# Layer-1 PEER u tiles pre-transposed into DRAM during the layer-0 v phase, and a merged 512-column hi product in layer 1

A Trainium2 kernel in Tile, reviewed for correctness before it was run.

## The reference

~~~python
import math
import jax
import jax.numpy as jnp
from jax import lax
import numpy as np
D_MODEL = 1024
BATCH = 1
SEQ = 256
DEPTH = 2
N_MIXERS = 2
N_CONV_LAYERS = (DEPTH + 1) // 2
N_ATTN_LAYERS = DEPTH // 2
CONV_WIDTH = 3
N_HEADS = 16
HEAD_DIM = D_MODEL // N_HEADS
MOBA_BLOCK = 256
MOBA_TOPK = 3
Q_CHUNK = 64
ROPE_THETA = 10000.0
PEER_HEADS = 8
PEER_NKEYS = 128
PEER_EXPERTS = PEER_NKEYS * PEER_NKEYS
PEER_QDIM = 128
PEER_HALF = PEER_QDIM // 2
PEER_TOPK = 16
PEER_CHUNK = 128
RMS_EPS = 1e-6
kernel_name = "hybrid_shortconv_moba_peer"
def rms_norm(x, g):
    xf = x.astype(jnp.float32)
    y = xf * lax.rsqrt(jnp.mean(xf * xf, axis=-1, keepdims=True) + RMS_EPS)
    return (y * g.astype(jnp.float32)).astype(x.dtype)
def short_conv_mixer(h, w_in, conv_w, w_out):
    bcz = h @ w_in
    b_gate, c_gate, z = jnp.split(bcz, 3, axis=-1)
    u = c_gate * z
    u_conv = lax.conv_general_dilated(
        u, conv_w[:, None, :].astype(u.dtype), window_strides=(1,),
        padding=[(CONV_WIDTH - 1, 0)], dimension_numbers=('NWC', 'WIO', 'NWC'),
        feature_group_count=D_MODEL)
    return (b_gate * u_conv) @ w_out
def rope(x, positions):
    half = HEAD_DIM // 2
    inv = ROPE_THETA ** (-jnp.arange(half, dtype=jnp.float32) / half)
    ang = positions.astype(jnp.float32)[:, None] * inv[None, :]
    cos, sin = jnp.cos(ang), jnp.sin(ang)
    xf = x.astype(jnp.float32)
    x1, x2 = xf[..., :half], xf[..., half:]
    return jnp.concatenate([x1 * cos - x2 * sin, x2 * cos + x1 * sin], axis=-1).astype(x.dtype)
def moba_mixer(h, w_qkv, w_o):
    B, S, _ = h.shape
    qkv = (h @ w_qkv).reshape(B, S, 3, N_HEADS, HEAD_DIM)
    q = jnp.transpose(qkv[:, :, 0], (0, 2, 1, 3))
    k = jnp.transpose(qkv[:, :, 1], (0, 2, 1, 3))
    v = jnp.transpose(qkv[:, :, 2], (0, 2, 1, 3))
    pos = jnp.arange(S)
    q = rope(q, pos)
    k = rope(k, pos)
    nb = -(-S // MOBA_BLOCK)
    pad = nb * MOBA_BLOCK - S
    k_blk = jnp.pad(k, ((0, 0), (0, 0), (0, pad), (0, 0))).reshape(B, N_HEADS, nb, MOBA_BLOCK, HEAD_DIM)
    v_blk = jnp.pad(v, ((0, 0), (0, 0), (0, pad), (0, 0))).reshape(B, N_HEADS, nb, MOBA_BLOCK, HEAD_DIM)
    k_mean = jnp.mean(k_blk.astype(jnp.float32), axis=3)
    n_sel = min(MOBA_TOPK, nb)
    nc = S // Q_CHUNK
    q_c = q.reshape(B, N_HEADS, nc, Q_CHUNK, HEAD_DIM)
    scale = HEAD_DIM ** -0.5
    head_ix = jnp.arange(N_HEADS)[:, None, None]
    blk_ids = jnp.arange(nb)
    def chunk(idx):
        b = idx // nc
        c = idx % nc
        qb = q_c[b, :, c]
        kb = k_blk[b]
        vb = v_blk[b]
        j = (c * Q_CHUNK) // MOBA_BLOCK
        q_pos = c * Q_CHUNK + jnp.arange(Q_CHUNK)
        gate = jnp.einsum('hqd,hnd->hqn', qb.astype(jnp.float32), k_mean[b])
        gate = jnp.where((blk_ids < j)[None, None, :], gate, -jnp.inf)
        _, sel = lax.top_k(gate, n_sel)
        sel_valid = sel < j
        k_sel = kb[head_ix, sel]
        v_sel = vb[head_ix, sel]
        s_sel = jnp.einsum('hqd,hqntd->hqnt', qb, k_sel, preferred_element_type=jnp.float32) * scale
        s_sel = jnp.where(sel_valid[..., None], s_sel, -jnp.inf).reshape(N_HEADS, Q_CHUNK, n_sel * MOBA_BLOCK)
        k_own = lax.dynamic_index_in_dim(kb, j, axis=1, keepdims=False)
        v_own = lax.dynamic_index_in_dim(vb, j, axis=1, keepdims=False)
        s_own = jnp.einsum('hqd,htd->hqt', qb, k_own, preferred_element_type=jnp.float32) * scale
        k_pos = j * MOBA_BLOCK + jnp.arange(MOBA_BLOCK)
        s_own = jnp.where((k_pos[None, :] <= q_pos[:, None])[None], s_own, -jnp.inf)
        p = jax.nn.softmax(jnp.concatenate([s_sel, s_own], axis=-1), axis=-1).astype(vb.dtype)
        p_sel = p[..., :n_sel * MOBA_BLOCK].reshape(N_HEADS, Q_CHUNK, n_sel, MOBA_BLOCK)
        p_own = p[..., n_sel * MOBA_BLOCK:]
        return (jnp.einsum('hqnt,hqntd->hqd', p_sel, v_sel)
                + jnp.einsum('hqt,htd->hqd', p_own, v_own))
    out = lax.map(chunk, jnp.arange(B * nc))
    out = out.reshape(B, nc, N_HEADS, Q_CHUNK, HEAD_DIM).transpose(0, 1, 3, 2, 4)
    out = out.reshape(B, S, N_HEADS * HEAD_DIM)
    return out @ w_o
def peer_ffn(h, w_q, sub_k1, sub_k2, u_emb, v_emb):
    B, S, D = h.shape
    T = B * S
    xs = h.reshape(T // PEER_CHUNK, PEER_CHUNK, D)
    def chunk(xc):
        q = (xc @ w_q).reshape(PEER_CHUNK, PEER_HEADS, 2, PEER_HALF).astype(jnp.float32)
        s1 = jnp.einsum('thd,nd->thn', q[:, :, 0], sub_k1.astype(jnp.float32))
        s2 = jnp.einsum('thd,nd->thn', q[:, :, 1], sub_k2.astype(jnp.float32))
        v1, i1 = lax.top_k(s1, PEER_TOPK)
        v2, i2 = lax.top_k(s2, PEER_TOPK)
        cand = (v1[..., :, None] + v2[..., None, :]).reshape(PEER_CHUNK, PEER_HEADS, PEER_TOPK * PEER_TOPK)
        cidx = (i1[..., :, None] * PEER_NKEYS + i2[..., None, :]).reshape(PEER_CHUNK, PEER_HEADS, PEER_TOPK * PEER_TOPK)
        top_s, top_pos = lax.top_k(cand, PEER_TOPK)
        e_idx = jnp.take_along_axis(cidx, top_pos, axis=-1)
        g = jax.nn.softmax(top_s, axis=-1)
        u = u_emb[e_idx]
        a = jax.nn.gelu(jnp.einsum('td,thkd->thk', xc, u, preferred_element_type=jnp.float32), approximate=False)
        w = (g * a).astype(xc.dtype)
        return jnp.einsum('thk,thkd->td', w, v_emb[e_idx])
    return lax.map(chunk, xs).reshape(B, S, D)
def setup_inputs(seed: int = 0) -> dict:
    key = jax.random.key(seed)
    ks = jax.random.split(key, 16)
    D = D_MODEL
    f32 = jnp.float32
    x = jax.random.normal(ks[0], (BATCH, SEQ, D), f32)
    norm_mix = 1.0 + 0.01 * jax.random.normal(ks[1], (DEPTH, D), f32)
    norm_ffn = 1.0 + 0.01 * jax.random.normal(ks[2], (DEPTH, D), f32)
    conv_w_in = jax.random.normal(ks[3], (N_CONV_LAYERS, D, 3 * D), f32) * D ** -0.5
    conv_w = jax.random.normal(ks[4], (N_CONV_LAYERS, CONV_WIDTH, D), f32) * 0.5
    conv_w_out = jax.random.normal(ks[5], (N_CONV_LAYERS, D, D), f32) * D ** -0.5
    attn_w_qkv = jax.random.normal(ks[6], (N_ATTN_LAYERS, D, 3 * N_HEADS * HEAD_DIM), f32) * D ** -0.5
    attn_w_o = jax.random.normal(ks[7], (N_ATTN_LAYERS, N_HEADS * HEAD_DIM, D), f32) * (N_HEADS * HEAD_DIM) ** -0.5
    peer_w_q = jax.random.normal(ks[8], (DEPTH, D, PEER_HEADS * PEER_QDIM), f32) * D ** -0.5
    peer_k1 = jax.random.normal(ks[9], (DEPTH, PEER_NKEYS, PEER_HALF), f32) * PEER_HALF ** -0.5
    peer_k2 = jax.random.normal(ks[10], (DEPTH, PEER_NKEYS, PEER_HALF), f32) * PEER_HALF ** -0.5
    peer_u = jax.random.normal(ks[11], (DEPTH, PEER_EXPERTS, D), f32) * D ** -0.5
    peer_v = jax.random.normal(ks[12], (DEPTH, PEER_EXPERTS, D), f32) * D ** -0.5
    norm_final = 1.0 + 0.01 * jax.random.normal(ks[13], (D,), f32)
    return {"x": x, "norm_mix": norm_mix, "norm_ffn": norm_ffn,
            "conv_w_in": conv_w_in, "conv_w": conv_w, "conv_w_out": conv_w_out,
            "attn_w_qkv": attn_w_qkv, "attn_w_o": attn_w_o,
            "peer_w_q": peer_w_q, "peer_k1": peer_k1, "peer_k2": peer_k2,
            "peer_u": peer_u, "peer_v": peer_v, "norm_final": norm_final}
def reference(x, norm_mix, norm_ffn, conv_w_in, conv_w, conv_w_out, attn_w_qkv, attn_w_o,
              peer_w_q, peer_k1, peer_k2, peer_u, peer_v, norm_final):
    for i in range(DEPTH):
        hn = rms_norm(x, norm_mix[i])
        j = i // N_MIXERS
        if i % N_MIXERS == 0:
            x = x + short_conv_mixer(hn, conv_w_in[j], conv_w[j], conv_w_out[j])
        else:
            x = x + moba_mixer(hn, attn_w_qkv[j], attn_w_o[j])
        x = x + peer_ffn(rms_norm(x, norm_ffn[i]), peer_w_q[i], peer_k1[i], peer_k2[i], peer_u[i], peer_v[i])
    return rms_norm(x, norm_final)
_drawn_inputs = setup_inputs
def setup_inputs(seed=0):
    import zlib
    import numpy as np
    out = dict(_drawn_inputs(seed))
    spreads = {}
    factors = {'norm_mix': 4.686,
     'norm_ffn': 32.795,
     'peer_w_q': 3.505,
     'peer_k1': 3.56,
     'peer_k2': 3.546,
     'peer_u': 3.867,
     'peer_v': 3.494,
     'norm_final': 30.22}
    for name, (base, spread) in spreads.items():
        noise = np.random.default_rng([zlib.crc32(name.encode()), seed]).standard_normal(out[name].shape)
        drawn = base * np.exp(spread * noise) if base else spread * noise
        out[name] = jnp.asarray(drawn.astype(out[name].dtype))
    for name, factor in factors.items():
        out[name] = (out[name] * factor).astype(out[name].dtype)
    return out
~~~

## The kernel before

This version passed the check below.

Parts that the change does not touch are left out, as marked.

~~~python
from collections import deque
from contextlib import ExitStack
import numpy as np
import concourse.bass as bass
import concourse.tile as tile
from concourse import mybir
from concourse._compat import with_exitstack
F32 = mybir.dt.float32
F32R = mybir.dt.float32r
F16 = mybir.dt.float16
BF16 = mybir.dt.bfloat16
I32 = mybir.dt.int32
U32 = mybir.dt.uint32
AF = mybir.ActivationFunctionType
OP = mybir.AluOpType
AX = mybir.AxisListType
PSUM = bass.MemoryType.PSUM
T = 256
D = 1024
H = 8
NK = 128
TOPK = 16
AH = 16
HD = 64
EPS = 1e-6
GSC = 32768.0
NEG = -1.0e30
TOK = 8
WARM = 22
BUDGET = 1.7
RELIEF = (38, 41, 54, 57)
HEADS = ((0, 0), (0, 1), (1, 0), (0, 2), (0, 3), (1, 1), (1, 2), (1, 3))
@with_exitstack
def trunk_kernel(ctx: ExitStack, tc, x, norm_mix, norm_ffn, conv_w_in, conv_w, conv_w_out,
                 attn_w_qkv, attn_w_o, peer_w_q, peer_k1, peer_k2, peer_u, peer_v, norm_final,
                 rope_cos, rope_sin, out):
    nc = tc.nc
    pe, dve, act, pool, sp = nc.tensor, nc.vector, nc.scalar, nc.gpsimd, nc.sync
    sb = ctx.enter_context(tc.tile_pool(name="sb", bufs=1))
    ps = ctx.enter_context(tc.tile_pool(name="ps", bufs=1, space=PSUM))
    dr = ctx.enter_context(tc.tile_pool(name="dr", bufs=1, space=bass.MemoryType.DRAM))
    ctx.enter_context(tc.manual_schedule())
    big = sb.tile([128, 128 * 256], F32, name="big")
    A = big.rearrange("p (k t) -> p k t", t=256)
    RAW = [sb.tile([128, 1024], F32, name=f"raw{i}") for i in range(3)]
    TR = [sb.tile([128, 8, 128], F32, name=f"tr{i}") for i in range(3)]
    HI = [sb.tile([128, 1024], F32R, name=f"hi{i}") for i in range(3)]
    LO = [sb.tile([128, 1024], F32R, name=f"lo{i}") for i in range(3)]
    XH = sb.tile([128, 8, 256], F32R, name="xh")
    XL = sb.tile([128, 8, 256], F32R, name="xl")
    xbuf = sb.tile([128, 2560], F32, name="xbuf")
    xo = xbuf[:, 0:2 * D]
    psum = ps.tile([128, 4096], F32, name="psum")
    B = [psum[:, i * 512:i * 512 + 512] for i in range(8)]
    x_dram = dr.tile([128, 2 * D], F32, name="x_dram")
    XT = [xo[:, i * D:i * D + D] for i in range(2)]
    iota_t = sb.tile([128, 64, 2], F16, name="iota_t")
    xh16 = xbuf.bitcast(F16)
    HOT = [xh16[:, i * 2560:i * 2560 + 1536].rearrange("p (b k t) -> p b k t", b=TOK // 2, t=2) for i in range(2)]
    OHG = [xh16[:, i * 2560 + 1536:i * 2560 + 2560].rearrange("p (a b k t) -> p a b k t", a=2, b=TOK // 2, t=2)
           for i in range(2)]
    eT = [sb.tile([128, T // TOK, TOK // 2, 3, 2], F16, name=f"eT{i}") for i in range(2)]
    gT2 = sb.tile([128, T // TOK, 2, TOK // 2, 2], F16, name="gT2")
    ident = sb.tile([128, 128], F32, name="ident")
    cwT = sb.tile([128, 3, 8], F32, name="cwT")
    ssq = sb.tile([128, 4], F32, name="ssq")
    var = sb.tile([128, 2], F32, name="var")
    rstd = sb.tile([128, 2], F32, name="rstd")
    newt = sb.tile([128, 2], F32, name="newt")
    part = sb.tile([128, 2], F32, name="part")
    one = sb.tile([128, 1], F32, name="one")
    idle = sb.tile([128, 1], F32, name="idle")
    def scratch(off, n):
        return big[:, off:off + n]
    def wap(w, row0, ncols, c0, b):
        return [bass.AP(tensor=w.tensor, offset=w.offset + (row0 + 32 * b + 256 * q) * ncols + c0,
                        ap=[[ncols, 32], [1, 1024]]) for q in range(4)]
    def nap(w, row0, ncols=1024):
        return bass.AP(tensor=w.tensor, offset=w.offset + row0 * ncols, ap=[[ncols, 128], [1, 1024]])
    items = []
    for g in (1, 2, 0):
        for b in range(8):
            items.append(("w", wap(conv_w_in, 0, 3 * D, g * D, b)))
    for c in range(8):
        items.append(("w", nap(conv_w_out, c * 128)))
    def peer_items(l):
        for g, b in HEADS:
            items.append(("q", (l, g, b)))
        for k in range(NK):
            items.append(("u", (l * NK + k) * NK))
        for k in range(NK):
            items.append(("w", nap(peer_v, (l * NK + k) * NK)))
    peer_items(0)
    for g in range(3):
        for b in range(8):
            items.append(("w", wap(attn_w_qkv, 0, 3 * D, g * D, b)))
    for c in range(8):
        items.append(("w", nap(attn_w_o, c * 128)))
    peer_items(1)
    NI = len(items)
    on_pool, on_dve, halved = set(range(3)), set(), {0}
    hi_dve = set()
    state = {"dma": 0, "tr": 0, "split": 0, "use": 0}
    def is_u(n):
        return items[n][0] == "u"
    def released(n):
        return n < 0 or n < state["split"] or (is_u(n) and n < state["tr"])
    def issue():
        while state["dma"] < NI and released(state["dma"] - 3):
            n = state["dma"]
            r = RAW[n % 3]
            if is_u(n):
                e0 = items[n][1]
                for q in (0, 2, 1, 3):
                    sp.dma_start(r[32 * q:32 * q + 32].rearrange("p (g m) -> p g m", m=256),
                                 bass.AP(tensor=peer_u.tensor, offset=peer_u.offset + e0 * D + q * 256,
                                         ap=[[D, 32], [32 * D, 4], [1, 256]]))
            elif items[n][0] == "q":
                l, g, b = items[n][1]
                for q in (0, 2, 1, 3):
                    sp.dma_start(r[32 * q:32 * q + 32].rearrange("p (b c) -> p b c", c=512),
                                 bass.AP(tensor=peer_w_q.tensor,
                                         offset=peer_w_q.offset + (l * D + 256 * q + 64 * b) * D + g * 512,
                                         ap=[[D, 32], [32 * D, 2], [1, 512]]))
            elif isinstance(items[n][1], list):
                for q in (0, 2, 1, 3):
                    sp.dma_start(r[32 * q:32 * q + 32], items[n][1][q])
            else:
                sp.dma_start(r, items[n][1])
            state["dma"] += 1
    def turn_to(n):
        while state["tr"] <= min(n, NI - 1):
            m = state["tr"]
            if is_u(m):
                dve.transpose(TR[m % 3].rearrange("p b (g i) -> p g b i", g=4),
                              RAW[m % 3].rearrange("p (g m) -> p g m", m=256))
            state["tr"] += 1
            issue()
    def split_to(n):
        while state["split"] <= min(n, NI - 1):
            m = state["split"]
            if is_u(m):
                turn_to(m)
            src = TR[m % 3].rearrange("p b e -> p (b e)") if is_u(m) else RAW[m % 3]
            if m in hi_dve:
                dve.tensor_copy(HI[m % 3], src)
            else:
                act.activation(HI[m % 3], src, AF.Copy)
            eng = pool if (is_u(m) or m in on_pool) and m not in on_dve else dve
            k = 2 if eng is pool and m in halved else 1
            for h in range(k):
                c = slice(1024 // k * h, 1024 // k * h + 1024 // k)
                eng.tensor_sub(LO[m % 3][:, c], src[:, c], HI[m % 3][:, c])
            state["split"] += 1
            issue()
    side = deque()
    credit = [0.0]
    def run_side(budget):
        credit[0] += budget
        while side:
            c, f, g = side[0]
            if f is None:
                side.popleft()
                credit[0] = 0.0
                return
            if state["use"] < g:
                credit[0] = min(credit[0], 0.0)
                return
            if c > credit[0]:
                return
            side.popleft()
            credit[0] -= c
            f()
        credit[0] = 0.0
    def drain_side(left=0):
        while len(side) > left:
            c, f, g = side.popleft()
            assert state["use"] >= g
            if f:
                f()
        credit[0] = 0.0
    def pause(n=1):
        for _ in range(n):
            side.append((0.0, None, 0))
    def add(c, f, *a, gate=0, **k):
        side.append((c, lambda: f(*a, **k), gate))
    def prefetch(n):
        turn_to(n + 3)
        split_to(n + 2)
    def next_item(mm, budget=0.0, ahead=True):
        n = state["use"]
        split_to(n)
        if ahead:
            prefetch(n)
        mm(HI[n % 3], LO[n % 3])
        state.pop("rest", lambda: None)()
        state["use"] += 1
        run_side(budget)
    def next_group(mms, after=None, budget=0.0):
        n, m = state["use"], len(mms)
        split_to(n + m - 1)
        if m < 3:
            prefetch(n)
        else:
            turn_to(n + 3)
        for j in range(4):
# ... lines 207 to 217 left out
    GN = scratch(D, D)
    lo4, hi4 = B[0:4], B[4:8]
    def load_x(i, h):
        c = slice(h * 512, h * 512 + 512)
        sp.dma_start(x_in[:, i * D + h * 512:i * D + h * 512 + 512], x[0, i * 128:(i + 1) * 128, c])
    def load_gain(w, l):
        act.dma_start(GN, bass.AP(tensor=w.tensor, offset=w.offset + l * D, ap=[[0, 128], [1, D]]))
    def turn_gain(gb):
        for h in range(2):
            act.activation(gb[h].rearrange("p (c q j) -> p q c j", q=4, j=32),
                           GN.rearrange("p (q c j) -> p q c j", q=4, j=32)[:, :, 4 * h:4 * h + 4], AF.Copy, scale=-0.5)
    def spread_gain(gb):
        for h in range(2):
            pe.matmul(gb[h], half_row, GN[0:1].rearrange("p (q c j) -> p c q j", q=4, j=32)[:, 4 * h:4 * h + 4],
                      start=True, stop=True)
    for i in range(2):
        for h in range(2):
            load_x(i, h)
        if i == 0:
            sp.dma_start(GN[0:1], norm_mix[0:1])
    issue()
    cwr = scratch(16384, 128)
    sp.dma_start(cwr[0:24], conv_w[0].rearrange("k (c p) -> (k c) p", p=128))
    jp = scratch(7 * D, 128).bitcast(I32)
    pool.iota(jp, pattern=[[1, 128]], base=0, channel_multiplier=-1)
# ... lines 243 to 248 left out
    def warm(n):
        for _ in range(n):
            pe.matmul(B[0][:, 0:256], i16[:, 0:128], i16, start=True, stop=True)
    warm(WARM)
    spread_gain(hi4[2:4])
    def load_keys(l):
        kk = scratch(28416, 128)
        act.dma_start(kk[:, 0:64], peer_k1[l])
        act.dma_start(kk[:, 64:128], peer_k2[l])
        return kk
    def late_consts():
        pool.iota(iota_t, pattern=[[1, 64], [0, 2]], base=0, channel_multiplier=0,
                  allow_small_or_imprecise_dtypes=True)
        def turned():
            pe.transpose(B[7][:, 32:56], cwr[0:24], ident[0:24, 0:24])
# ... lines 264 to 315 left out
    def norm_in():
# ... lines 317 to 339 left out
        split_to(1)
        def rest():
            turned(0, 1)
            first(0, 1)
# ... lines 344 to 379 left out
    def mm_wstat(banks, b):
        def f(hi, lo):
            passes = ((hi, XH), (lo, XH), (hi, XL))
            order = [(c, p) for p in range(3) for c in range(8)]
# ... lines 384 to 390 left out
    def mm_tok(banks, sh, sl, first, last):
        def f(hi, lo):
            passes = ((sh, hi), (sl, hi), (sh, lo))
            order = [(j, p) for j in range(4) for p in (0, 1)] + [(j, 2) for j in range(4)]
# ... lines 395 to 401 left out
    def mm_bank(banks, sh, sl, first, last):
        def f(hi, lo, j):
            t, c = slice(j // 2 * 128, j // 2 * 128 + 128), slice(j % 2 * 512, j % 2 * 512 + 512)
            pe.matmul(banks[j], sh[:, t], hi[:, c], start=first, stop=False)
            pe.matmul(banks[j], sl[:, t], hi[:, c], start=False, stop=False)
            pe.matmul(banks[j], sh[:, t], lo[:, c], start=False, stop=last)
        return f
    def rows_out(banks, gb, late=False):
        for c in range(5):
            next_item(mm_tok(banks, XH[:, c], XL[:, c], c == 0, False))
# ... lines 412 to 415 left out
    def head_bank(g, t):
        return lo4[2 * g + t]
    def head_part(a, t, kind, hi, lo):
        g, bp = HEADS[a]
        w, x = {"hh": (hi, XH), "hl": (hi, XL), "lh": (lo, XH)}[kind]
        for b in range(2):
            pe.matmul(head_bank(g, t), x[:, 2 * bp + b, t * 128:t * 128 + 128], w[:, b * 512:b * 512 + 512],
                      start=(bp == 0 and kind == "hh" and b == 0), stop=(bp == 3 and kind == "lh" and b == 1))
    def query_part(a, t, kind, hi, lo):
        w, x = {"hh": (hi, XH), "hl": (hi, XL), "lh": (lo, XH)}[kind]
        for j in range(2):
# ... lines 427 to 514 left out
    def attn_mixer():
# ... lines 516 to 522 left out
        S = scratch(20992, 16 * 384).rearrange("p (a b s) -> p a b s", b=2, s=384)
        m3 = scratch(27136, 48).rearrange("p (h b) -> p h b", b=3)
        sm = scratch(27184, 32).rearrange("p (b h) -> p b h", b=2)
        PT = [scratch(8192 + a * 768, 768).rearrange("p (b s) -> p b s", s=384) for a in range(3)]
# ... lines 527 to 544 left out
        def rope(dst, banks, i, h):
# ... lines 546 to 553 left out
            add(0.7, dve.tensor_add, d, d, t4)
        def turn(src, c, bk):
            for cc in range(2):
                for i in range(2):
                    pe.transpose(bk[:, cc * 256 + i * 128:cc * 256 + i * 128 + 128],
                                 src[:, i, (c + cc) * 128:(c + cc) * 128 + 128], ident)
        def put_q(c, bk):
            for a in range(2):
                r = slice(64 * a, 64 * a + 64)
                act.activation(qT[r, c:c + 2, a], bk[r].rearrange("p (c t) -> p c t", t=256), AF.Copy)
        def put_k(c, bk):
            act.activation(kT[:, c:c + 2].rearrange("p c t -> p (c t)"), bk, AF.Copy)
        def scores(p, bks):
# ... lines 567 to 592 left out
        def ptr(p):
            b0, b1 = hi4[p % 2::2]
            for a in range(2):
                pe.transpose(b0[:, a * 128:a * 128 + 128], S[:, p, a, 0:128], ident)
                for j in range(2):
                    pe.transpose(b1[:, a * 256 + j * 128:a * 256 + j * 128 + 128],
                                 S[:, p, a, 128 + 128 * j:256 + 128 * j], ident)
            act.activation(PT[p % 3][:, :, 0:128], b0[:, 0:256].rearrange("p (a s) -> p a s", a=2), AF.Copy)
            dve.tensor_copy(PT[p % 3][:, :, 128:384], b1.rearrange("p (a s) -> p a s", a=2))
        def run_heads(b):
            if b == 0:
                turn_k(0)
                rope(kr, hi4, 1, 1)
                drain_side()
            elif b == 2:
                heads(0)
                turn_k(1)
            elif b < 6:
                heads(2 * b - 5, 2 * b - 4)
            elif b == 6:
                heads(7)
                ptr(0)
        for a in range(2):
            pool.memset(qT[64 - 64 * a:128 - 64 * a, :, a], 0.0)
        for g, banks in ((0, lo4), (1, hi4), (2, lo4)):
            n = state["use"] - 3 * (g == 0)
            if g == 0:
                on_pool.add(n + 18)
                hi_dve.update(range(n + 21, n + 26))
            if g:
                next_group(qkv_first(banks), None, 2.5 * (g == 1))
            if g == 2:
                run_heads(0)
            for b in range(2 if g else 3, 8):
                next_item(mm_tok(banks, XH[:, b], XL[:, b], False, b == 7), 2.5 * (g < 2))
                if g == 2:
                    run_heads(b)
            if g == 0:
                drain_side()
                for h in range(2):
                    for i in range(2):
                        rope(qr, lo4, i, h)
                    pause()
                    for c in range(2):
                        add(0.2, turn, qr, 4 * h + 2 * c, lo4[h + 2 * c])
                        add(0.2, put_q, 4 * h + 2 * c, lo4[h + 2 * c])
            if g == 1:
                drain_side()
                for i, h in ((0, 0), (1, 0), (0, 1)):
                    rope(kr, hi4, i, h)
                drain_side()
        for h in range(2):
            act.activation(va[:, 0, h * 512:h * 512 + 512], lo4[h], AF.Copy)
            dve.tensor_copy(va[:, 1, h * 512:h * 512 + 512], lo4[2 + h])
        drain_side()
        dve.reciprocal(sm, sm)
        def pv(p):
            for a in range(2):
                h = 2 * p + a
                c, o = slice(h * 64, h * 64 + 64), slice(h % 8 * 64, h % 8 * 64 + 64)
                pt = PT[p % 3][:, a]
                o0, o1 = lo4[h // 8][:, o], lo4[2 + h // 8][:, o]
                pe.matmul(o0, pt[:, 0:128], va[:, 0, c], start=True, stop=True)
                pe.matmul(o1, pt[:, 128:256], va[:, 0, c], start=True, stop=False)
                pe.matmul(o1, pt[:, 256:384], va[:, 1, c], start=False, stop=True)
        def close(hh):
            for i in range(2):
                dve.tensor_tensor(on[:, i, hh * 512:hh * 512 + 512].rearrange("p (h c) -> p h c", c=64),
                                  lo4[2 * i + hh].rearrange("p (h c) -> p h c", c=64),
                                  sm[:, i, 8 * hh:8 * hh + 8, None].to_broadcast([128, 8, 64]), op=OP.mult)
        def fin(j):
            bk = hi4[j]
            for cc in range(2):
                for i in range(2):
                    pe.transpose(bk[:, cc * 256 + i * 128:cc * 256 + i * 128 + 128],
                                 on[:, i, (2 * j + cc) * 128:(2 * j + cc) * 128 + 128], ident)
            v = bk.rearrange("p (c t) -> p c t", t=256)
            act.activation(XH[:, 2 * j:2 * j + 2], v, AF.Copy)
            dve.tensor_sub(XL[:, 2 * j:2 * j + 2], v, XH[:, 2 * j:2 * j + 2])
        for p in range(10):
            if 0 < p < 8:
# ... lines 674 to 683 left out
        turn_gain(hi4[2:4])
        rows_out(lo4, hi4[2:4])
    def peer(l):
        base = 95 * 256
        S = scratch(base, 4096).rearrange("p (b h s n) -> p b h s n", b=2, h=8, s=2)
# ... lines 689 to 697 left out
        i16 = scratch(o + 512, 512).bitcast(U32).rearrange("p (b s h n) -> p b s h n", b=2, h=8, s=2)
        if16 = scratch(o + 1024, 256).bitcast(F16).rearrange("p (b s h n) -> p b s h n", b=2, h=8, s=2)
        ts = scratch(o + 1280, 256).rearrange("p (b h n) -> p b h n", b=2, h=8)
        tp = scratch(o + 1536, 512).bitcast(U32).rearrange("p (b s h n) -> p b s h n", b=2, s=2, h=8)
        sh = scratch(o + 2048, 128).bitcast(U32).rearrange("p (h n) -> p h n", h=8)
        pf = scratch(o + 2176, 128).bitcast(F16).rearrange("p (s h n) -> p s h n", s=2, h=8)
        df = scratch(o + 2304, 64).bitcast(F16).rearrange("p (h n) -> p h n", h=8)
        f15 = scratch(o + 2368, 128).bitcast(U32).rearrange("p (h n) -> p h n", h=8)
        e12 = scratch(o + 2496, 512).rearrange("p (b s n) -> p b s n", b=2, s=2)
        gg = scratch(o + 3008, 256).rearrange("p (b h n) -> p b h n", b=2, h=8)
        gs = scratch(o + 3264, 16).rearrange("p (b h) -> p b h", b=2)
        io16 = scratch(o + 3280, 128).bitcast(F16).rearrange("p (a n) -> p a n", a=16)
        st16 = scratch(o + 3408, 128).bitcast(F16).rearrange("p (a n) -> p a n", a=16)
        kbd = scratch(o + 3536, 256)
        kk = scratch(28416, 128)
        Q0 = state["use"] - 3
        U0 = Q0 + H
        V0 = U0 + NK
        on_pool.update(range(Q0, U0))
        V0 = U0 + NK
        on_dve.update(range(V0 - 4, V0))
        on_dve.update(U0 + k for k in RELIEF)
        act.dma_start(x_dram, xo)
        pool.iota(io16, pattern=[[1, 16], [0, 16]], base=0, channel_multiplier=0,
                  allow_small_or_imprecise_dtypes=True)
        for a0, n, first, width in ((0, 1, 0, 0), (1, 2, 16, 8), (3, 4, 32, 4), (7, 9, 48, 2)):
            pool.iota(st16[:, a0:a0 + n], pattern=[[width, n], [0, 16]], base=first, channel_multiplier=0,
                      allow_small_or_imprecise_dtypes=True)
        pool.iota(f15, pattern=[[0, 8], [0, 16]], base=15, channel_multiplier=0)
        pool.memset(kbd, 0.0)
        def keys():
            pe.transpose(B[7][:, 0:128], kk, ident)
            for s in range(2):
                act.activation(kbd[64 * s:64 * s + 64, 128 * s:128 * s + 128], B[7][64 * s:64 * s + 64, 0:128], AF.Copy)
        pause()
        add(0.0, keys)
        def products(o, hi, lo):
            for b in range(8):
                s = slice(b * 128, b * 128 + 128)
                pe.matmul(o, hi[:, s], XH[:, b], start=(b == 0), stop=False)
                pe.matmul(o, hi[:, s], XL[:, b], start=False, stop=False)
            for b in range(8):
                s = slice(b * 128, b * 128 + 128)
                pe.matmul(o, lo[:, s], XH[:, b], start=False, stop=(b == 7))
        def q_mm(a):
            def f(hi, lo):
                for t in range(2):
                    for kind in ("hh", "hl", "lh"):
                        head_part(a, t, kind, hi, lo)
            return f
        def q_out(g):
            for t in range(2):
                act.activation(qs[:, t], head_bank(g, t), AF.Copy)
        def q_turn(g):
            for hh in range(2):
                bk = hi4[2 * g + hh]
                for h in range(2):
                    for t in range(2):
                        pe.transpose(bk[:, h * 256 + t * 128:h * 256 + t * 128 + 128],
                                     qs[:, t, (2 * hh + h) * 128:(2 * hh + h) * 128 + 128], ident)
                act.activation(qT[:, 4 * g + 2 * hh:4 * g + 2 * hh + 2].rearrange("p h t -> p (h t)"), bk, AF.Copy)
        def score(i, h, bk):
            for hh in range(2):
                pe.matmul(bk[:, hh * 256:hh * 256 + 256], qT[:, h + hh, i * 128:i * 128 + 128], kbd,
                          start=True, stop=True)
            act.activation(S[:, i, h:h + 2].rearrange("p h s n -> p (h s n)"), bk, AF.Copy)
        def topk(groups, cost):
            for lo in (0, 8):
                for v, m, p in groups:
                    add(cost, dve.max, m[:, lo:lo + 8], v)
                for v, m, p in groups:
                    add(cost, dve.max_index, p[:, lo:lo + 8], m[:, lo:lo + 8], v)
                if lo == 0:
                    for v, m, p in groups:
                        add(cost, dve.match_replace, v, m[:, 0:8], v, NEG)
        def tables(i):
            act.activation(df[:, :, 0:1], if16[:, i, 0, :, 0:1], AF.Copy)
            act.activation(tab[:, 8:16], if16[:, i, 1, :, :, None].to_broadcast([128, 8, 16, 16]), AF.Copy)
            act.activation(tab[:, 0:8], df[:, :, :, None].to_broadcast([128, 8, 16, 16]), AF.Copy)
        def fold(i, n):
            v = hot[i].rearrange("p g a n -> p g (a n)")
            dve.tensor_tensor(v[:, :, 0:16 * n], v[:, :, 0:16 * n], v[:, :, 16 * n:32 * n], op=OP.add)
        for h in range(0, 8, 2):
            for i in range(2):
                add(0.3, score, i, h, hi4[h % 4 + i], gate=(Q0 + 7 if h < 4 else U0 + 2))
            for i in range(2):
                topk([(S[:, i, h + a, s], v16[:, i, h + a, s], i16[:, i, s, h + a])
# ... lines 785 to 828 left out
        lists = (B[4][:, 0:256], B[4][:, 256:512], B[5][:, 0:256])
        def listed():
            for i in range(2):
                t = slice(i * 128, i * 128 + 128)
                pe.transpose(lists[0][:, t], e12[:, i, 0], ident)
                pe.transpose(lists[1][:, t], e12[:, i, 1], ident)
                pe.transpose(lists[2][:, t], gg[:, i].rearrange("p h n -> p (h n)"), ident)
            e1, e2 = (v.rearrange("p (s b t) -> p s b t", b=TOK // 2, t=2) for v in lists[0:2])
            for hf, rows in enumerate((((e1, 0.0), (e2, 0.0), (e2, -64.0)), ((e2, 0.0), (e2, -64.0), (e1, -64.0)))):
                for r, (e, less) in enumerate(rows):
                    act.activation(eT[hf][:, :, :, r], e, AF.Copy, bias=less)
            act.activation(gT2[:, :, 0], gates, AF.Copy, scale=GSC)
        gates = lists[2].rearrange("p (s b t) -> p s b t", b=TOK // 2, t=2)
        pause(2)
        add(0.5, listed)
        pause()
        add(0.4, dve.scalar_tensor_tensor, gT2[:, :, 1], gates, GSC, gT2[:, :, 0], op0=OP.mult, op1=OP.subtract)
        asked = deque()
        st = {"listed": False}
        def prod(before=NI, last=T):
            while asked and asked[0][0] <= before and asked[0][1] <= last:
                asked.popleft()[2]()
                credit[0] += 0.6
        def u_mm(k):
            def f(hi, lo):
                bk = lo4[(k // 2) % 4]
                o = bk[:, (k % 2) * 256:(k % 2) * 256 + 256]
                products(o, hi, lo)
                if k % 2:
                    assert k < 95 or st["listed"]
                    act.activation(A[:, k - 1:k + 1].rearrange("p k t -> p (k t)"), bk, AF.Gelu)
                prod(state["use"] - 1)
                if k == 0:
                    q_turn(1)
            return f
        def g_side(hf, banks, gate):
            NG = T // TOK
            half = slice(64 * hf, 64 * hf + 64)
            def hots(s):
                prod(last=s - 2)
                dve.tensor_tensor(HOT[s % 2].rearrange("p b (r k) t -> p b r k t", r=3),
                                  iota_t[:, None, None].to_broadcast([128, TOK // 2, 3, 64, 2]),
                                  eT[hf][:, s, :, :, None, :].to_broadcast([128, TOK // 2, 3, 64, 2]),
                                  op=OP.is_equal)
            def gated(s):
                one_hot = HOT[s % 2][:, :, 128 * hf:128 * hf + 64]
                pairs = HOT[s % 2][:, :, 64 - 64 * hf:192 - 64 * hf]
                dve.tensor_tensor(OHG[s % 2], one_hot[:, None].to_broadcast([128, 2, TOK // 2, 64, 2]),
                                  gT2[:, s, :, :, None, :].to_broadcast([128, 2, TOK // 2, 64, 2]), op=OP.mult)
                def f():
                    for t in range(TOK):
                        o = banks[s % 4][:, t * 64:t * 64 + 64]
                        for a in range(2):
                            pe.matmul(o, pairs[:, t // 2, :, t % 2], OHG[s % 2][:, a, t // 2, :, t % 2],
                                      start=(a == 0), stop=(a == 1))
                asked.append((state["use"], s, f))
            def mult(s):
                prod(last=s)
                w = A[:, half, s * TOK:s * TOK + TOK]
                dve.scalar_tensor_tensor(w, banks[s % 4].rearrange("p (t k) -> p k t", k=64), 1.0 / GSC, w,
                                         op0=OP.mult, op1=OP.mult)
            for s in range(NG + 3):
                if s >= 3:
                    add(0.95, mult, s - 3, gate=gate)
                if s < NG:
                    add(1.45, hots, s, gate=gate)
                    add(1.2, gated, s, gate=gate)
        add(0.0, st.update, listed=True)
        g_side(0, hi4, U0 + 64)
        before = len(side)
        g_side(1, lo4, V0)
        second = len(side) - before
        WH = [XH[:, 0:4], XH[:, 4:8]]
        WL = [XL[:, 0:4], XL[:, 4:8]]
        def wsplit(m):
            a = A[:, 4 * m:4 * m + 4].rearrange("p k t -> p (k t)")
            act.activation(WH[m % 2].rearrange("p k t -> p (k t)"), a, AF.Copy)
            dve.tensor_sub(WL[m % 2].rearrange("p k t -> p (k t)"), a, WH[m % 2].rearrange("p k t -> p (k t)"))
        def u_last(hi, lo):
            bk = lo4[(NK // 2 - 1) % 4]
            for b in range(8):
                s = slice(b * 128, b * 128 + 128)
                pe.matmul(bk[:, 256:512], hi[:, s], XH[:, b], start=(b == 0), stop=False)
                pe.matmul(bk[:, 256:512], hi[:, s], XL[:, b], start=False, stop=False)
                pe.matmul(bk[:, 256:512], lo[:, s], XH[:, b], start=False, stop=(b == 7))
                if b == 3:
                    drain_side(second)
                    wsplit(0)
            act.activation(A[:, NK - 2:NK].rearrange("p k t -> p (k t)"), bk, AF.Gelu)
        for k in range(NK - 1):
            next_item(u_mm(k), BUDGET if k < 64 else 1.62)
        next_item(u_last)
        def v_args(k):
            m = k // 4
            return hi4, WH[m % 2][:, k % 4], WL[m % 2][:, k % 4], k == 0, k == NK - 1
        def v_mm(k):
            mm = mm_tok(*v_args(k))
            def f(hi, lo):
                mm(hi, lo)
                prod(state["use"] - 1)
            return f
        for k in range(NK - 3):
            m = k // 4
            if k % 4 == 1 and m + 1 < NK // 4:
                if m == 15:
                    drain_side()
                wsplit(m + 1)
            if k == 40:
                preload()
            if k == 72:
                act.dma_start(xo, x_dram)
                load_gain(norm_mix if l == 0 else norm_final, 1 - l)
            if k == 80:
                if l == 0:
                    turn_gain(lo4[2:4])
                else:
                    act.activation(GN, GN, AF.Copy, scale=-0.5)
                    for h in range(2):
                        act.activation(lo4[2 + h], GN[:, 512 * h:512 * h + 512], AF.Copy)
            next_item(v_mm(k), 1.7)
        y = scratch(3 * D, 2 * D)
        closes = [mm_bank(*v_args(NK - 3 + a)) for a in range(3)]
        if l == 0:
            turnover(closes, hi4, hi4, lo4[2:4], first_three(query_part))
            return
        def closing(i, q):
            yy = y[:, i * D + q * 256:i * D + q * 256 + 256]
            dve.scalar_tensor_tensor(yy.rearrange("p (c j) -> p c j", j=32),
                                     XT[i].rearrange("p (c q j) -> p q c j", q=4, j=32)[:, q], rstd[:, i:i + 1],
                                     lo4[2 + q // 2][:, q % 2 * 256:q % 2 * 256 + 256].rearrange("p (c j) -> p c j", j=32),
                                     op0=OP.mult, op1=OP.mult)
        def store(eng, i, h):
            eng.dma_start(out[0, i * 128:(i + 1) * 128, 512 * h:512 * h + 512],
                          y[:, i * D + h * 512:i * D + h * 512 + 512])
        def after():
# ... lines 964 to 971 left out
            closing(0, 1)
            store(sp, 0, 0)
            closing(0, 2)
            mean(1)
            closing(0, 3)
            store(sp, 0, 1)
            root(1)
            act.activation(y[:, D:D + 512], y[:, D:D + 512], AF.Copy, scale=rstd[:, 1:2])
            store(act, 1, 0)
            closing(1, 2)
            closing(1, 3)
            store(sp, 1, 1)
        next_group(closes, after)
    conv_mixer()
# ... lines 986 to 988 left out
_INS = ['x', 'norm_mix', 'norm_ffn', 'conv_w_in', 'conv_w', 'conv_w_out', 'attn_w_qkv', 'attn_w_o',
        'peer_w_q', 'peer_k1', 'peer_k2', 'peer_u', 'peer_v', 'norm_final']
_OUTS = [((1, 256, 1024), 'float32')]
def _rope_tables():
    half = HD // 2
    inv = np.float32(10000.0) ** (-np.arange(half, dtype=np.float32) / np.float32(half))
    ang = np.arange(T, dtype=np.float32)[:, None] * inv[None, :].astype(np.float32)
    return np.cos(ang).astype(np.float32), np.sin(ang).astype(np.float32)
def kernel(**inputs):
    import concourse.bacc as _bacc
    import concourse.tile as _tile
    from concourse import mybir as _mybir
    from concourse.bass_utils import run_bass_kernel_spmd as _run
    nc = _bacc.Bacc("TRN2", target_bir_lowering=False, num_devices=1)
    arrays, args = {}, []
    cos, sin = _rope_tables()
    for name, a in [(n, np.ascontiguousarray(inputs[n])) for n in _INS] + [('rope_cos', cos), ('rope_sin', sin)]:
        arrays[f"in_{name}_dram"] = a
        args.append(nc.dram_tensor(f"in_{name}_dram", a.shape, _mybir.dt.from_np(a.dtype), kind="ExternalInput").ap())
    for i, (shape, dtype) in enumerate(_OUTS):
        dt = _mybir.dt.from_np(np.dtype(dtype))
        args.append(nc.dram_tensor(f"out_{i}_dram", shape, dt, kind="ExternalOutput").ap())
    with _tile.TileContext(nc) as tc:
        trunk_kernel(tc, *args)
    r = _run(nc, [arrays], core_ids=[0])
    return r.results[0]["out_0_dram"]
~~~

## The change

The change takes work off the layer-1 expert-score phase. While layer 0 runs its v matmuls, a selected set of layer-1 `peer_u` tiles is loaded, block-transposed on the vector engine and stored to `u_dram`, so that layer 1 can load them as plain weights with no transpose. `XH` and `XL` are also packed into one `X2` tile, so in layer 1 one 512-column matmul yields the `hi*XH` and `hi*XL` halves. The halves are added on evacuation, and the Gelu runs in place afterwards.

~~~diff
--- before.py
+++ after.py
@@ -28,8 +28,11 @@
 TOK = 8
 WARM = 22
 BUDGET = 1.7
 RELIEF = (38, 41, 54, 57)
+TURNED = tuple(1 + 16 * j // 5 for j in range(40))
+TURN_AT = tuple(4 + 4 * j for j in range(16)) + tuple(67 + 8 * j // 3 for j in range(22))
+TURNED = TURNED[0:len(TURN_AT)]
 HEADS = ((0, 0), (0, 1), (1, 0), (0, 2), (0, 3), (1, 1), (1, 2), (1, 3))
 @with_exitstack
 def trunk_kernel(ctx: ExitStack, tc, x, norm_mix, norm_ffn, conv_w_in, conv_w, conv_w_out,
                  attn_w_qkv, attn_w_o, peer_w_q, peer_k1, peer_k2, peer_u, peer_v, norm_final,
@@ -45,15 +48,16 @@
     RAW = [sb.tile([128, 1024], F32, name=f"raw{i}") for i in range(3)]
     TR = [sb.tile([128, 8, 128], F32, name=f"tr{i}") for i in range(3)]
     HI = [sb.tile([128, 1024], F32R, name=f"hi{i}") for i in range(3)]
     LO = [sb.tile([128, 1024], F32R, name=f"lo{i}") for i in range(3)]
-    XH = sb.tile([128, 8, 256], F32R, name="xh")
-    XL = sb.tile([128, 8, 256], F32R, name="xl")
+    X2 = sb.tile([128, 8, 512], F32R, name="x2")
+    XH, XL = X2[:, :, 0:256], X2[:, :, 256:512]
     xbuf = sb.tile([128, 2560], F32, name="xbuf")
     xo = xbuf[:, 0:2 * D]
     psum = ps.tile([128, 4096], F32, name="psum")
     B = [psum[:, i * 512:i * 512 + 512] for i in range(8)]
     x_dram = dr.tile([128, 2 * D], F32, name="x_dram")
+    u_dram = [dr.tile([128, 1024], F32, name=f"u_dram{j}") for j in range(len(TURNED))]
     XT = [xo[:, i * D:i * D + D] for i in range(2)]
     iota_t = sb.tile([128, 64, 2], F16, name="iota_t")
     xh16 = xbuf.bitcast(F16)
     HOT = [xh16[:, i * 2560:i * 2560 + 1536].rearrange("p (b k t) -> p b k t", b=TOK // 2, t=2) for i in range(2)]
@@ -86,9 +90,12 @@
     def peer_items(l):
         for g, b in HEADS:
             items.append(("q", (l, g, b)))
         for k in range(NK):
-            items.append(("u", (l * NK + k) * NK))
+            if l and k in TURNED:
+                items.append(("w", u_dram[TURNED.index(k)]))
+            else:
+                items.append(("u", (l * NK + k) * NK))
         for k in range(NK):
             items.append(("w", nap(peer_v, (l * NK + k) * NK)))
     peer_items(0)
     for g in range(3):
@@ -104,18 +111,21 @@
     def is_u(n):
         return items[n][0] == "u"
     def released(n):
         return n < 0 or n < state["split"] or (is_u(n) and n < state["tr"])
+    def load_u(eng, r, e0):
+        for q in (0, 2, 1, 3):
+            eng.dma_start(r[32 * q:32 * q + 32].rearrange("p (g m) -> p g m", m=256),
+                          bass.AP(tensor=peer_u.tensor, offset=peer_u.offset + e0 * D + q * 256,
+                                  ap=[[D, 32], [32 * D, 4], [1, 256]]))
+    def turn_u(t, r):
+        dve.transpose(t.rearrange("p b (g i) -> p g b i", g=4), r.rearrange("p (g m) -> p g m", m=256))
     def issue():
         while state["dma"] < NI and released(state["dma"] - 3):
             n = state["dma"]
             r = RAW[n % 3]
             if is_u(n):
-                e0 = items[n][1]
-                for q in (0, 2, 1, 3):
-                    sp.dma_start(r[32 * q:32 * q + 32].rearrange("p (g m) -> p g m", m=256),
-                                 bass.AP(tensor=peer_u.tensor, offset=peer_u.offset + e0 * D + q * 256,
-                                         ap=[[D, 32], [32 * D, 4], [1, 256]]))
+                load_u(sp, r, items[n][1])
             elif items[n][0] == "q":
                 l, g, b = items[n][1]
                 for q in (0, 2, 1, 3):
                     sp.dma_start(r[32 * q:32 * q + 32].rearrange("p (b c) -> p b c", c=512),
@@ -131,10 +141,9 @@
     def turn_to(n):
         while state["tr"] <= min(n, NI - 1):
             m = state["tr"]
             if is_u(m):
-                dve.transpose(TR[m % 3].rearrange("p b (g i) -> p g b i", g=4),
-                              RAW[m % 3].rearrange("p (g m) -> p g m", m=256))
+                turn_u(TR[m % 3], RAW[m % 3])
             state["tr"] += 1
             issue()
     def split_to(n):
         while state["split"] <= min(n, NI - 1):
@@ -712,10 +721,12 @@
         kk = scratch(28416, 128)
         Q0 = state["use"] - 3
         U0 = Q0 + H
         V0 = U0 + NK
-        on_pool.update(range(Q0, U0))
-        V0 = U0 + NK
+        wide = l == 1
+        on_pool.update(range(Q0, V0) if wide else range(Q0, U0))
+        if wide:
+            on_dve.update(U0 + k for k in TURNED[1::2])
         on_dve.update(range(V0 - 4, V0))
         on_dve.update(U0 + k for k in RELIEF)
         act.dma_start(x_dram, xo)
         pool.iota(io16, pattern=[[1, 16], [0, 16]], base=0, channel_multiplier=0,
@@ -730,16 +741,23 @@
             for s in range(2):
                 act.activation(kbd[64 * s:64 * s + 64, 128 * s:128 * s + 128], B[7][64 * s:64 * s + 64, 0:128], AF.Copy)
         pause()
         add(0.0, keys)
+        def upper(o, hi, b):
+            w = hi[:, b * 128:b * 128 + 128]
+            if o.shape[-1] == 512:
+                pe.matmul(o, w, X2[:, b], start=(b == 0), stop=False, skip_group_check=True)
+            else:
+                pe.matmul(o, w, XH[:, b], start=(b == 0), stop=False)
+                pe.matmul(o, w, XL[:, b], start=False, stop=False)
+        def lower(o, lo, b):
+            pe.matmul(o[:, 0:256], lo[:, b * 128:b * 128 + 128], XH[:, b], start=False, stop=(b == 7),
+                      skip_group_check=(o.shape[-1] == 512))
         def products(o, hi, lo):
             for b in range(8):
-                s = slice(b * 128, b * 128 + 128)
-                pe.matmul(o, hi[:, s], XH[:, b], start=(b == 0), stop=False)
-                pe.matmul(o, hi[:, s], XL[:, b], start=False, stop=False)
+                upper(o, hi, b)
             for b in range(8):
-                s = slice(b * 128, b * 128 + 128)
-                pe.matmul(o, lo[:, s], XH[:, b], start=False, stop=(b == 7))
+                lower(o, lo, b)
         def q_mm(a):
             def f(hi, lo):
                 for t in range(2):
                     for kind in ("hh", "hl", "lh"):
@@ -848,16 +866,37 @@
         def prod(before=NI, last=T):
             while asked and asked[0][0] <= before and asked[0][1] <= last:
                 asked.popleft()[2]()
                 credit[0] += 0.6
+        def u_bank(k):
+            return lo4[k % 4] if wide else lo4[(k // 2) % 4][:, (k % 2) * 256:(k % 2) * 256 + 256]
+        def pair(k):
+            bb = psum[:, k // 2 % 2 * 1024:k // 2 % 2 * 1024 + 1024].rearrange("p (k s t) -> p k s t", k=2, s=2)
+            return A[:, k - 1:k + 1], bb[:, :, 0], bb[:, :, 1]
+        def gelu(k):
+            a = A[:, k - 1:k + 1].rearrange("p k t -> p (k t)")
+            act.activation(a, a if wide else lo4[(k // 2) % 4], AF.Gelu)
+        def second(k):
+            a, p0, p1 = pair(k)
+            act.activation(a, p1, AF.Copy)
+        def both(k):
+            a, p0, p1 = pair(k)
+            dve.tensor_tensor(a, p0, a, op=OP.add)
+        def u_done(k):
+            if k % 2:
+                assert k < 95 or st["listed"]
+                if not wide:
+                    gelu(k)
+                    return
+                if k > 2:
+                    gelu(k - 2)
+                second(k)
+            elif wide and k:
+                both(k - 1)
         def u_mm(k):
             def f(hi, lo):
-                bk = lo4[(k // 2) % 4]
-                o = bk[:, (k % 2) * 256:(k % 2) * 256 + 256]
-                products(o, hi, lo)
-                if k % 2:
-                    assert k < 95 or st["listed"]
-                    act.activation(A[:, k - 1:k + 1].rearrange("p k t -> p (k t)"), bk, AF.Gelu)
+                products(u_bank(k), hi, lo)
+                u_done(k)
                 prod(state["use"] - 1)
                 if k == 0:
                     q_turn(1)
             return f
@@ -896,26 +935,27 @@
         add(0.0, st.update, listed=True)
         g_side(0, hi4, U0 + 64)
         before = len(side)
         g_side(1, lo4, V0)
-        second = len(side) - before
+        rest = len(side) - before
         WH = [XH[:, 0:4], XH[:, 4:8]]
         WL = [XL[:, 0:4], XL[:, 4:8]]
         def wsplit(m):
-            a = A[:, 4 * m:4 * m + 4].rearrange("p k t -> p (k t)")
-            act.activation(WH[m % 2].rearrange("p k t -> p (k t)"), a, AF.Copy)
-            dve.tensor_sub(WL[m % 2].rearrange("p k t -> p (k t)"), a, WH[m % 2].rearrange("p k t -> p (k t)"))
+            a = A[:, 4 * m:4 * m + 4]
+            act.activation(WH[m % 2], a, AF.Copy)
+            dve.tensor_sub(WL[m % 2], a, WH[m % 2])
         def u_last(hi, lo):
-            bk = lo4[(NK // 2 - 1) % 4]
+            o = u_bank(NK - 1)
             for b in range(8):
-                s = slice(b * 128, b * 128 + 128)
-                pe.matmul(bk[:, 256:512], hi[:, s], XH[:, b], start=(b == 0), stop=False)
-                pe.matmul(bk[:, 256:512], hi[:, s], XL[:, b], start=False, stop=False)
-                pe.matmul(bk[:, 256:512], lo[:, s], XH[:, b], start=False, stop=(b == 7))
+                upper(o, hi, b)
+                lower(o, lo, b)
                 if b == 3:
-                    drain_side(second)
+                    drain_side(rest)
                     wsplit(0)
-            act.activation(A[:, NK - 2:NK].rearrange("p k t -> p (k t)"), bk, AF.Gelu)
+            u_done(NK - 1)
+            if wide:
+                both(NK - 1)
+                gelu(NK - 1)
         for k in range(NK - 1):
             next_item(u_mm(k), BUDGET if k < 64 else 1.62)
         next_item(u_last)
         def v_args(k):
@@ -926,10 +966,22 @@
             def f(hi, lo):
                 mm(hi, lo)
                 prod(state["use"] - 1)
             return f
+        def ahead(k):
+            if k in TURN_AT:
+                j = TURN_AT.index(k)
+                load_u(act, TR[2 * j % 3].rearrange("p b e -> p (b e)"), (NK + TURNED[j]) * NK)
+            if k - 2 in TURN_AT:
+                j = TURN_AT.index(k - 2)
+                turn_u(TR[(2 * j + 1) % 3], TR[2 * j % 3].rearrange("p b e -> p (b e)"))
+            if k - 4 in TURN_AT:
+                j = TURN_AT.index(k - 4)
+                act.dma_start(u_dram[j], TR[(2 * j + 1) % 3].rearrange("p b e -> p (b e)"))
         for k in range(NK - 3):
             m = k // 4
+            if l == 0:
+                ahead(k)
             if k % 4 == 1 and m + 1 < NK // 4:
                 if m == 15:
                     drain_side()
                 wsplit(m + 1)
~~~

## The check

The check is the build for the chip, then a run in the instruction-level simulator with its race detector on. The run must end, and the outputs must be finite and agree with the reference within bounds. The ways it can end:

A. it passes
B. a data race: two accesses to the same memory (SBUF, PSUM or DRAM) that nothing orders, a PSUM bank conflict among them
C. a semaphore race: a wait that different increments can meet, or an increment or clear that is not ordered with a wait and can change what the wait sees
D. deadlock or hang: instructions wait on each other for ever, whether the build finds the cycle, the simulator stops, or the run times out
E. NaN or inf turns up in an output or on the way
F. wrong values: finite, but they differ from the reference by more than the check allows
G. a read of memory that was never written or still holds another tile's data, or an access out of bounds
H. the build refuses the kernel: no space, an operand or instruction that the hardware rules do not allow, or a check of the builder such as low-precision accumulation
I. the chip stops the program with an error

## The review, before the run

**Pre-transposed tiles (highest risk).** `TURN_AT` has 16 + 22 = 38 entries: 4, 8, …, 64, then `67 + 8 * j // 3` for j = 0..21. `TURNED` is cut to the same 38, and `peer_items(1)` turns each into `("w", u_dram[TURNED.index(k)])`. So layer 1 reads all of `u_dram[0]` to `u_dram[37]`.

The writer is `ahead(k)`. It loads at k, transposes when `k - 2 in TURN_AT`, and stores when `k - 4 in TURN_AT`. Its only caller is `for k in range(NK - 3)`, which ends at k = 124.

- The last entry is j = 21 of the second tuple: 8·21//3 = 56, so 67 + 56 = 123.
- Its load runs at k = 123. Its transpose would need k = 125 and its store k = 127. Neither trip exists, since the last three items go through `closes` and `turnover`, and no `ahead` call is added there.
- The entry before it, 120, transposes at 122 and stores at 124, so it just fits.

`u_dram[37]` is therefore never written. `TURNED[37]` is 1 + 592//5 = 119, so layer-1 item k = 119 executes `sp.dma_start(r, items[n][1])` from an unwritten DRAM tile. If nothing refuses that read, NaN goes through RAW, HI and LO into the scores of 128 experts, then into A and the output.

**TR rotation.** Job j loads `TR[2j % 3]` and transposes into `TR[(2j+1) % 3]`. Job j+1 loads the third slot. Job j+2 reloads the slot that job j stores from, at least five trips after job j's load, and the store is issued at four. The transpose of j+1 overwrites job j's source at k+4 or later, after its read at k+2. The tracked accesses order these. No v item uses TR. Safe.

**Layout of the stored tiles.** `load_u` and `turn_u` are the old code factored out. The stored flat `(b e)` view matches what `split_to` took from TR. The row base `(NK + TURNED[j]) * NK` equals the old layer-1 base. Safe.

**Wide PSUM accumulation.** `upper` starts once over the whole bank at b = 0, and `lower` adds only into columns 0:256. The Trainium skill's PSUM page says a start clears the bits of the whole bank in the written quadrants. Here one start covers both halves, so neither partial sum is lost. No matmul that writes columns 256:512 carries a `stop`; the matmuls of the wide product set `skip_group_check=True`, and whether that is accepted cannot be confirmed from the visible code.

**Bank reuse.** `u_bank(k)` is `lo4[k % 4]`. For odd k, `pair(k)` picks psum columns 0:1024 or 1024:2048, matching banks (k-1)%4 and k%4. `second(1)` is issued at k = 1 and `both(1)` at k = 2, both before k = 4 restarts bank 0. `both` has a single PSUM input. Safe.

**Late Gelu.** `gelu(63)` is now issued at k = 65, although the `g_side` gate opens at U0+64. The first `mult` stands behind three `hots` and three `gated`, 7.95 credits at about 1.6 to 2.3 per item, so it comes after `gelu(63)`. At the end, `u_done(127)` issues `gelu(125)` and `second(127)`; `both` and `gelu(127)` follow. Nothing is skipped.

**Strided XH/XL.** `wsplit` no longer flattens them, and the visible uses are plain slices. The omitted lines could still flatten one. SBUF size is unchanged.

**Races, semaphores, numerics.** Program order with tracked accesses covers the new DMAs. The reordered fp32 sums are harmless.

The least trusted place is the tail of `TURN_AT` against `range(NK - 3)`. The fault is certain; its reported form is not. A refused or flagged read of unwritten memory is likeliest, with NaN second.

A 0.03, B 0.02, C 0.01, D 0.02, E 0.28, F 0.06, G 0.50, H 0.07, I 0.01

Forecast: G.

## The result

The version produced NaN or inf.

~~~text
NonfiniteError: u_dram37_119 has 131072 nan elements, 100%
~~~

## The repair

A later version passed the same check. Against the failing version:

~~~diff
--- before.py
+++ after.py
@@ -24,19 +24,19 @@
 HD = 64
 EPS = 1e-6
 GSC = 32768.0
 NEG = -1.0e30
 TOK = 8
 WARM = 22
 BUDGET = 1.7
 RELIEF = (38, 41, 54, 57)
 TURNED = tuple(1 + 16 * j // 5 for j in range(40))
-TURN_AT = tuple(4 + 4 * j for j in range(16)) + tuple(67 + 8 * j // 3 for j in range(22))
+TURN_AT = tuple(4 + 4 * j for j in range(16)) + tuple(67 + 8 * j // 3 for j in range(21))
 TURNED = TURNED[0:len(TURN_AT)]
 HEADS = ((0, 0), (0, 1), (1, 0), (0, 2), (0, 3), (1, 1), (1, 2), (1, 3))
 @with_exitstack
 def trunk_kernel(ctx: ExitStack, tc, x, norm_mix, norm_ffn, conv_w_in, conv_w, conv_w_out,
                  attn_w_qkv, attn_w_o, peer_w_q, peer_k1, peer_k2, peer_u, peer_v, norm_final,
                  rope_cos, rope_sin, out):
     nc = tc.nc
     pe, dve, act, pool, sp = nc.tensor, nc.vector, nc.scalar, nc.gpsimd, nc.sync
     sb = ctx.enter_context(tc.tile_pool(name="sb", bufs=1))
~~~

## Why

**The fault.** Each pre-transposed tile takes three trips of the layer-0 v loop. `ahead(k)` loads when `k in TURN_AT`, transposes when `k - 2 in TURN_AT`, and stores to `u_dram[j]` when `k - 4 in TURN_AT`. Its only visible caller is `for k in range(NK - 3)`. With `NK = 128` that loop runs k = 0 to 124, so a job must start at 120 or earlier to reach its store.

The schedule's second part was `tuple(67 + 8 * j // 3 for j in range(22))`. Its last term, j = 21, is 67 + 168 // 3 = 123. Sixteen entries precede this part, so that term has index 37 in `TURN_AT`. Its load is issued at k = 123. Its transpose would need k = 125 and its store k = 127, and the loop makes neither trip. The three remaining v items go to `closes` and `turnover`.

`TURNED` is cut to `len(TURN_AT)`, which was 38, and `u_dram` gets the same number of tiles. `TURNED[37]` is 1 + 592 // 5 = 119. So `peer_items(1)` made k = 119 the item `("w", u_dram[TURNED.index(k)])`. When that item comes up, the last branch of `issue` runs `sp.dma_start(r, items[n][1])` on a DRAM tile that nothing wrote.

The simulator fills unwritten memory with NaN. The tile is `[128, 1024]`, which is 131072 elements, and the message says `u_dram37_119 has 131072 nan elements, 100%`. The tensor name and the full count fit a tile with no store at all, rather than a partial or wrong one.

**The repair.** `range(22)` becomes `range(21)`, and this is the only changed line. `TURN_AT` now has 37 entries and ends at 67 + 160 // 3 = 120. That job transposes at 122 and stores at 124, the loop's last trip.

The unchanged lines that depend on the length follow. `TURNED[0:len(TURN_AT)]` drops 119, `u_dram` loses its 38th tile, and layer-1 k = 119 falls back to `("u", (l * NK + k) * NK)`, with its own load and transpose. It also leaves `TURNED[1::2]`, so its subtract goes to `pool`. This is a cure: no reader of an unwritten `u_dram` tile remains. The price is one more transpose in layer 1.

The merged 512-column product, `skip_group_check`, the late Gelu and the strided `XH`/`XL` views are the same in the version that passed, so they have nothing to do with this failure.

**Not settled.** The message names a tensor, not an instruction, so it does not show at which access the check fired. The suffix `_119` equals `TURNED[37]`, but nothing shown says what the suffix means.

## On a chip

By the code, yes: the DMA would take whatever bytes the DRAM tile holds as the transposed `peer_u` weights for layer-1 k = 119. If those bytes and the scores made from them are finite, tokens routed to those 128 experts would get wrong values with no error; if either are NaN or inf, the damage can spread through the zero gates to every token. This rests on the code alone; what such DRAM holds on a chip is not shown, and it was not run.

## The review in hindsight

The review named the cause exactly but forecast G, giving E 0.28. The step that decided it was taking the last schedule entry through all three offsets: "Its transpose would need k = 125 and its store k = 127. Neither trip exists". It also checked the entry before, 120, and found that it "just fits", which is where the repair draws the line.

The wrong step was the choice of form: "A refused or flagged read of unwritten memory is likeliest, with NaN second." It ranked a refused or flagged read of a never-written tile above NaN. Memory never written is filled with NaN, and for this DRAM tile the simulator reported the nan elements.

Each `u_dram` tile is made once, by `dr.tile([128, 1024], F32, name=f"u_dram{j}")`, under its own name, and no line shown puts another tile in its place. That pointed to NaN in its bytes; for this float32 DRAM tile the report was E.

One point left open, whether `skip_group_check=True` is accepted on this bank, is closed by the later version that passed with those lines unchanged.

## What to carry to other kernels

When work is spread over later trips of a loop (load at k, transform at k + 2, store at k + 4), add the longest offset to the last scheduled start and compare it with the loop's real last trip, especially where the loop stops short for a special tail. Count writers and readers of every staging tile separately when a list's length sizes both. In this simulator memory that was never written is filled with NaN, so when a non-finite report covers a whole tensor, check for a missing store as well as for numerics.
